# A change to a kernel

A Trainium2 kernel in Tile for eight cores. Each change is traced through the code before it is run; then its result is given, and at the end why.

## The inputs

From the reference program:

~~~python
D_MODEL = 2048
BATCH = 1
SEQ = 256
DEPTH = 1
EPS = 1e-6
D_MIX = D_MODEL
D_CONV = D_MIX // 4
CONV_WIDTH = 31
D_GLA = D_MIX // 2
GLA_HEADS = 4
GLA_DK = D_GLA // 2 // GLA_HEADS
GLA_DV = D_GLA // GLA_HEADS
GLA_KEY = GLA_HEADS * GLA_DK
GLA_RANK = 16
GLA_GATE_NORMALIZER = 16.0
GLA_CHUNK = 64
D_FOX = D_MIX - D_CONV - D_GLA
FOX_HEADS = 4
FOX_DH = D_FOX // FOX_HEADS
FOX_BLOCK = 128
IN_SPLITS = (D_CONV, D_CONV, GLA_KEY, GLA_KEY, D_GLA, D_GLA, GLA_RANK, D_FOX, D_FOX, D_FOX, FOX_HEADS)
D_IN = 2 * D_CONV + 2 * GLA_KEY + 2 * D_GLA + GLA_RANK + 3 * D_FOX + FOX_HEADS
N_GROUPS = 4
EXPERTS_PER_GROUP = 8
D_EXPERT = D_MODEL // 4
TOP_K_INNER = 2
kernel_name = 'hymba_style_conv_gla_fox_hmoe'
_drawn_inputs = setup_float32
def setup_float32(seed: int = 0) -> dict:
    key = jax.random.key(0)
    ks = jax.random.split(key, 24)
    f32 = jnp.float32
    nrm = lambda k, shape, s: jax.random.normal(k, shape, f32) * s
    L = DEPTH
    return {
        'x': nrm(ks[0], (BATCH, SEQ, D_MODEL), 1.0),
        'norm1_g': 1.0 + nrm(ks[1], (L, D_MODEL), 0.02),
        'w_in': nrm(ks[2], (L, D_MODEL, D_IN), D_MODEL ** -0.5),
        'conv_w': nrm(ks[3], (L, CONV_WIDTH, D_CONV), CONV_WIDTH ** -0.5),
        'conv_b': nrm(ks[4], (L, D_CONV), 0.01),
        'conv_ln_g': 1.0 + nrm(ks[5], (L, D_CONV), 0.02),
        'conv_ln_b': nrm(ks[6], (L, D_CONV), 0.01),
        'gla_w2': nrm(ks[7], (L, GLA_RANK, GLA_KEY), GLA_RANK ** -0.5),
        'gla_b2': nrm(ks[8], (L, GLA_KEY), 0.01),
        'gla_norm_g': 1.0 + nrm(ks[9], (L, GLA_DV), 0.02),
        'fox_f_b': 2.0 + nrm(ks[10], (L, FOX_HEADS), 0.5),
        'w_out': nrm(ks[11], (L, D_MIX, D_MODEL), D_MIX ** -0.5),
        'norm2_g': 1.0 + nrm(ks[12], (L, D_MODEL), 0.02),
        'router_group_w': nrm(ks[13], (L, D_MODEL, N_GROUPS), D_MODEL ** -0.5),
        'router_group_b': nrm(ks[14], (L, N_GROUPS), 0.01),
        'router_expert_w': nrm(ks[15], (L, N_GROUPS, D_MODEL, EXPERTS_PER_GROUP), D_MODEL ** -0.5),
        'router_expert_b': nrm(ks[16], (L, N_GROUPS, EXPERTS_PER_GROUP), 0.01),
        'ffn_w_gate': nrm(ks[17], (L, N_GROUPS, EXPERTS_PER_GROUP, D_MODEL, D_EXPERT), D_MODEL ** -0.5),
        'ffn_w_up': nrm(ks[18], (L, N_GROUPS, EXPERTS_PER_GROUP, D_MODEL, D_EXPERT), D_MODEL ** -0.5),
        'ffn_w_down': nrm(ks[19], (L, N_GROUPS, EXPERTS_PER_GROUP, D_EXPERT, D_MODEL), D_EXPERT ** -0.5),
        'final_norm_g': 1.0 + nrm(ks[20], (D_MODEL,), 0.02),
    }
def setup_float32(seed=0):
    import zlib
    import numpy as np
    out = dict(_drawn_inputs(seed))
    spreads = {}
    factors = {'conv_b': 5.547,
     'conv_ln_g': 17.144,
     'conv_ln_b': 34.989,
     'gla_b2': 24.744,
     'gla_norm_g': 13.041,
     'router_group_b': 14.442,
     'router_expert_b': 14.041,
     'final_norm_g': 8.21,
     'fox_f_b': 3.196,
     'norm2_g': 4.461}
    for name, (base, spread) in spreads.items():
        noise = np.random.default_rng([zlib.crc32(name.encode()), seed]).standard_normal(out[name].shape)
        drawn = base * np.exp(spread * noise) if base else spread * noise
        out[name] = __import__('jax').numpy.asarray(drawn.astype(out[name].dtype))
    for name, factor in factors.items():
        out[name] = (out[name] * factor).astype(out[name].dtype)
    return out
def setup_inputs():
    return {k: jnp.asarray(v).astype(jnp.bfloat16) for k, v in setup_float32(0).items()}
~~~

## The kernel

This version passes the check below. Parts that the changes do not touch are left out, as marked.

~~~python
from contextlib import ExitStack
from concourse import mybir
import concourse.bass as bass
from concourse.replica_groups import get_cc_xor_peer_info
F32 = mybir.dt.float32
F16 = mybir.dt.float16
BF = mybir.dt.bfloat16
I32 = mybir.dt.int32
ALU = mybir.AluOpType
ACTF = mybir.ActivationFunctionType
AX = mybir.AxisListType
ET = mybir.EngineType
EPS = 1e-6
GROUPS = [list(range(8))]
ALL8 = ("core_a", "core_b", "hbm")
BIG = 1e30
CAP = 64
NW, NL = 6, 3
OUTSTANDING = 4
def input_shard_spec():
    ex = (None, ("core_a", "core_b"), "hbm", None, None)
    return {"w_out": (None, ALL8, None), "ffn_w_gate": ex, "ffn_w_up": ex, "ffn_w_down": ex}
def kernel(tc, ins, outs):
    nc = tc.nc
    V, A, G, PE, SP = nc.vector, nc.scalar, nc.gpsimd, nc.tensor, nc.sync
    out = outs[0]
    pid = nc.partition_id()
    role = (pid // 2 + 1) // 2
    def ts2(eng, o, i, s1, s2, op0, op1):
        return eng.tensor_scalar(out=o, in0=i, scalar1=s1, scalar2=s2, op0=op0, op1=op1)
    with ExitStack() as st, nc.allow_low_precision(reason="0/1 sums and fp16 values"):
        cst = st.enter_context(tc.sbuf_pool(name="cst", bufs=1))
# ... lines 33 to 35 left out
        def bank(dt=F32):
            return psp.tile([128, 512 if dt == F32 else 1024], dt, name="bk", tag="bk")
        compute = {e: role for e in (ET.PE, ET.Activation, ET.DVE, ET.Pool)}
        tc.switch_hint(compute, 3, "role")
        mhalf = cst.tile([128, 2], F32, name="mhalf")
        G.memset(mhalf[:], -0.5)
        def dep(a, b, cls):
            a, b = (getattr(x, "ins", x) for x in (a, b))
            tc.add_manual_dep(a, b.name, mybir.DependencyInfo(cls, mybir.DependencyReason.DATA), reason="order")
        def order_after(a, b):
            dep(a, b, mybir.DependencyClass.NoSync)
        def rsq(o):
            return G.tensor_tensor(out=o, in0=o, in1=mhalf[0:o.shape[0], 0:o.shape[1]], op=ALU.pow)
        early = tc.sbuf_pool(name="early", bufs=1)
        ep = early.__enter__()
        xt = ep.tile([128, 2, 2048], BF, name="xt")
        for i in range(2):
            (A if i else SP).dma_start(out=xt[:, i, :], in_=ins["x"][0, i * 128:(i + 1) * 128, :])
        pa = cst.tile([20, 128], BF, name="pa")
        SP.dma_start(out=pa[0:16, :], in_=ins["norm1_g"][0].rearrange("(k p) -> k p", p=128))
        cwa = ep.tile([31, 512], BF, name="cwa")
        w2a = ep.tile([16, 512], BF, name="w2a")
        pb = cst.tile([26, 128], BF, name="pb")
        cvb = cst.tile([1, 512], BF, name="cvb")
        fb = cst.tile([1, 4], BF, name="fb")
        def row_params(names, r0):
            for name, n in names:
                SP.dma_start(out=pb[r0:r0 + n, :], in_=ins[name][0].rearrange("(k p) -> k p", p=128))
                r0 += n
        w0 = ep.tile([128, 16, 256], BF, name="w0")
        w1 = ep.tile([128, 16, 256], BF, name="w1")
        w2 = ep.tile([128, 16, 256], BF, name="w2")
        w3 = ep.tile([128, 8, 16], BF, name="w3")
        win = ins["w_in"][0]
        def snap(v, hi):
            return SP.snap(nc.s_assert_within(v, 0, hi, skip_runtime_bounds_check_because="a function of the core index, in range for all 8"))
        def wl(dst, off, rows=slice(None)):
            n = dst.shape[2]
            SP.dma_start(out=dst, in_=win[rows, bass.ds(snap(off, 5652 - n), n)].rearrange("(k p) c -> p k c", p=128))
        me = SP.partition_id()
        ph, h2 = snap(me % 2, 1), snap(me // 2, 3)
        rr = snap((h2 + 1) // 2, 2)
        fox = snap(rr // 2, 1)
        gla = snap(rr - 2 * fox, 1)
        wl(w3[:], 4096 + 1540 * fox, bass.ds(snap(1024 * ph, 1024), 1024))
        wl(w0[:], 256 * ph + gla * (768 + 256 * ph + 256 * h2) + 4112 * fox)
        SP.dma_start(out=cwa[:], in_=ins["conv_w"][0])
        SP.dma_start(out=pa[16:20, :], in_=ins["gla_b2"][0].rearrange("(k p) -> k p", p=128))
        SP.dma_start(out=w2a[:], in_=ins["gla_w2"][0])
        g2w = ep.tile([2, 1024], BF, name="g2w")
# ... lines 86 to 93 left out
        wo = mid.tile([128, 2, 2048], BF, name="wo", tag="m8", bufs=3)
        SP.dma_start(out=wo[:], in_=ins["w_out"][0].rearrange("(k p) c -> p k c", p=128))
        wrg = cst.tile([128, 2, 32], BF, name="wrg")
        wre = cst.tile([128, 4, 2, 64], BF, name="wre")
        rbb = cst.tile([32, 36], BF, name="rbb")
        g2r = cst.tile([128, 2, 8], BF, name="g2r")
        fgb = cst.tile([128, 512], BF, name="fgb")
        fgr = cst.tile([4, 512], BF, name="fgr")
# ... lines 102 to 108 left out
        def sdma(o, i):
            d = SP.dma_start(out=o, in_=i)
            if len(hist) >= OUTSTANDING:
                dep(d, hist[-OUTSTANDING], mybir.DependencyClass.Sync)
            hist.append(d)
            if small and len(hist) > 2:
                o, i = small.pop(0)
                SP.dma_start(out=o, in_=i)
        def load_w(t, idx):
            if idx < 8:
                src, c0, width = (wg_d, wu_d)[idx // 4], 0, 512
            else:
                src, c0, width = wd_d, 512 * (idx - 8), 512 if idx < 11 else 256
            step = 1024 // width
            for c in range(0, 512, width):
                for kk in range(4):
                    r0 = 128 * kk + (512 * (idx % 4) if idx < 8 else 0)
                    for e in range(0, 4, step):
                        sdma(t[:, 4 * kk + e:4 * kk + e + step, c:c + width], src[e:e + step, r0:r0 + 128, c0 + c:c0 + c + width].rearrange("e p c -> p e c"))
        W = []
        for idx in range(NW):
            t = wts.tile([128, 16, 512], BF, name="wt", tag="wt")
            load_w(t, idx)
            W.append(t)
        ones = cst.tile([128, 128], F32, name="ones")
        V.memset(ones[:], 1.0)
        idf = cst.tile([128, 128], F32, name="idf")
        G.affine_select(out=idf[:], in_=ones[:], pattern=[[-1, 128]], compare_op=ALU.is_equal, fill=0.0, base=0, channel_multiplier=1)
        idh = cst.tile([128, 128], F16, name="idh")
        V.tensor_copy(idh[:], idf[:])
        idb = cst.tile([128, 128], BF, name="idb")
        V.tensor_copy(idb[:], idf[:])
        pidv = nc.vector.partition_id()
        peh = nc.tensor.partition_id() % 2
        selx = cst.tile([128, 2, 32], BF, name="selx")
        V.memset(selx[:], 0.0)
        for i in range(2):
            V.tensor_copy(selx[:, i, 16 * i:16 * i + 16], idb[:, bass.ds(pidv * 16, 16)])
        sel = cst.tile([128, 2, 32], F16, name="sel")
        V.memset(sel[:], 0.0)
        for i in range(2):
            V.tensor_reduce(out=sel[:, i, 16 * i:16 * i + 16], in_=idf[:].rearrange("p (r a) -> p a r", a=16), axis=AX.X, op=ALU.add)
        tj = cst.tile([128, 32], F32, name="tj")
        V.tensor_reduce(out=tj[:], in_=idf[:].rearrange("p (j t) -> p t j", j=4), axis=AX.X, op=ALU.add)
        zt = cst.tile([128, 512], BF, name="zt")
        G.memset(zt[:], 0.0)
        last_pe = [None]
        def keep_warm(n):
            b = bank()
            for _ in range(n):
                d = PE.matmul(b[:], zt[:, 0:128], zt[:], start=True, stop=True)
                if last_pe[0] is not None:
                    order_after(d, last_pe[0])
                last_pe[0] = d
        selj = cst.tile([4, 4, 32], BF, name="selj")
        V.tensor_copy(selj[:], idb[0:4, 0:4].unsqueeze(2).to_broadcast([4, 4, 32]))
        own = cst.tile([128, 1], F32, name="own")
        V.tensor_reduce(out=own[:], in_=selx[:, 0, :], axis=AX.X, op=ALU.add)
        hT = ep.tile([128, 16, 256], F16, name="hT")
        sq = hT[:].rearrange("p k t -> p (k t)").rearrange("p (i d) -> p i d", i=2)
        ss = cst.tile([128, 2, 2], F32, name="ss")
        rs1 = cst.tile([128, 2], F32, name="rs1")
        dgx = cst.tile([128, 2, 128], F16, name="dgx")
        paf = cst.tile([128, 20], F32, name="paf")
        g1f = paf[:, 0:16]
        keep_warm(20)
        bks = [bank() for _ in range(8)]
        for i in range(2):
# ... lines 177 to 180 left out
            rsq(rs1[:, i:i + 1])
            V.tensor_scalar(out=dgx[:, i, :], in0=idh[:], scalar1=rs1[:, i:i + 1], scalar2=None, op0=ALU.mult)
            if i == 0:
                PE.transpose(bks[7][:].bitcast(BF)[:, 0:20], pa[:], idb[0:20, 0:20])
# ... lines 185 to 187 left out
        cwr = ep.tile([31, 256], BF, name="cwr")
        V.tensor_copy(cwr[:], cwa[:, bass.ds((pidv % 2) * 256, 256)])
        for b in range(8):
            v = bks[b][:].rearrange("p (k t) -> p k t", k=2)
            if b % 2 == 0:
                V.tensor_tensor(out=hT[:, 2 * b:2 * b + 2, :], in0=v, in1=g1f[:, 2 * b:2 * b + 2].unsqueeze(2).to_broadcast([128, 2, 256]), op=ALU.mult)
            else:
                for kk in range(2):
                    A.mul(hT[:, 2 * b + kk, :], v[:, kk, :], g1f[:, 2 * b + kk:2 * b + kk + 1])
        cwT = ep.tile([128, 2, 31], BF, name="cwT")
        bt = bank(BF)
        for c in range(2):
            PE.transpose(bt[:, 32 * c:32 * c + 31], cwr[:, 128 * c:128 * c + 128], idb[0:31, 0:31])
        V.tensor_scalar(out=cwT[:], in0=bt[:, 0:64].rearrange("p (c w) -> p c w", c=2)[:, :, 0:31], scalar1=0.5, scalar2=None, op0=ALU.mult)
        pcf = cst.tile([128, 8], F32, name="pcf")
        pbf = cst.tile([128, 26], F32, name="pbf")
        g2f = pbf[:, 10:26]
        def late_params():
            bt = bank(BF)
            PE.transpose(bt[:, 0:26], pb[:], idb[0:26, 0:26])
            V.tensor_copy(pbf[:], bt[:, 0:26])
        ut = cst.tile([128, 128], F32, name="ut")
        G.affine_select(out=ut[:], in_=ones[:], pattern=[[1, 128]], compare_op=ALU.is_gt, fill=0.0, base=0, channel_multiplier=-1)
        iot = cst.tile([128, 2, 4, 32], F16, name="iot")
        G.iota(iot[:], pattern=[[32, 2], [0, 4], [1, 32]], base=0, channel_multiplier=0, allow_small_or_imprecise_dtypes=True)
        msk = ep.tile([128, 2, 64], F32, name="msk")
# ... lines 214 to 216 left out
        rst = ep.tile([128, 4, 64], F32, name="rst")
        G.memset(rst[:], 1.0)
        G.memset(rst[:, :, 0:1], 0.0)
        one2 = ep.tile([2, 256], F32, name="one2")
        G.memset(one2[:], 1.0)
        one1 = ep.tile([1, 256], F16, name="one1")
        G.memset(one1[:], 1.0)
        mneg = ep.tile([128, 128], BF, name="mneg")
        G.affine_select(out=mneg[:], in_=zt[:, 0:128], pattern=[[-1, 128]], compare_op=ALU.is_ge, fill=-BIG, base=0, channel_multiplier=1)
        rsc = cst.tile([128, 2], F32, name="rsc")
        stt = mid.tile([128, 4], F32, name="stt")
        G.memset(stt[:], 0.0)
        mix = mid.tile([128, 2, 256], F16, name="mix")
        stall = mid.tile([128, 8, 4], F32, name="stall")
        yc = ep.tile([128, 2, 256], F32, name="yc")
        byt = []
        def tok(i):
            return byt[i][:, 0:264].rearrange("p (c n) -> p c n", c=2)
        def proj_cm(dst, w, c0, n):
            for k in range(16):
                PE.matmul(dst, w[:, k, c0:c0 + n], hT[:, k, :], start=(k == 0), stop=(k == 15))
        def proj_tm(dst, w, tiles=range(2)):
            for i in tiles:
                for k in range(16):
                    PE.matmul(dst[:, 256 * i:256 * i + 256], hT[:, k, 128 * i:128 * i + 128], w[:, k, :], start=(k == 0), stop=(k == 15))
        xo = cst.tile([128, 512], BF, name="xo")
        def residual():
            bx = bank()
            for i in range(2):
                for j in range(4):
                    PE.matmul(bx[32 * j:32 * j + 32, :], selx[:, i, :], xt[:, i, 512 * j:512 * j + 512], start=(i == 0), stop=(i == 1), tile_position=(0, 32 * j))
            A.copy(xo[:], bx[:])
            bt = bank(BF)
            for c in range(8):
                last_pe[0] = PE.transpose(bt[:, 2 * c:2 * c + 2], g2w[:, c::8], idb[0:2, 0:2])
            V.tensor_copy(g2r[:], bt[:, 0:16].rearrange("p (c q) -> p q c", c=8))
        qk = ep.tile([128, 3, 256], F16, name="qk")
        ba = bank()
        for c in range(2):
            proj_cm(ba[:, 256 * c:256 * c + 256], w0, 128 * c, 128)
        A.copy(qk[:, 0:2, :], ba[:].rearrange("p (c t) -> p c t", c=2))
        low = ep.tile([16, 2, 256], F32, name="low")
        bl = bank()
        for k in range(8):
            PE.matmul(bl[0:16, 0:256], w3[:, k, :], hT[:, bass.ds(peh * 8 + k, 1), :].rearrange("p o t -> p (o t)"), start=(k == 0), stop=(k == 7))
        A.copy(low[:, 0, :], bl[0:16, 0:256])
        part = mid.tile([128, 4, 2, 512], F16, name="part", tag="m8", bufs=3)
        recv = mid.tile([128, 4, 2, 512], F16, name="recv", tag="m8", bufs=3)
        stc = ExitStack()
        cc = stc.enter_context(tc.collective(replica_groups=GROUPS, shared_outs=[stall[:], recv[:], qk[:, 2, :], low[:, 1, :]], sems=4, stream="st"))
        for arm in tc.SwitchCoreId([ET.Pool], n=128):
            peer = get_cc_xor_peer_info(arm.logical, 1, node_id_4=arm.node_id_4)
            for dst, src in ((qk[:, 2, :], qk[:, 1 - arm.logical % 2, :]), (low[:, 1, :], low[:, 0, :])):
                cc.remote_dma(dst, src, remote_sem=cc.sems[3], pid=peer.peer_pid,
                              routing_id=peer.peer_routing_id, dma_engine_mask=peer.peer_dma_mask)
        cc.wait_inc(cc.sems[3], 2 * peer.peer_dma_mask.bit_count(), acquire=[qk[:, 2, :], low[:, 1, :]])
        def conv_arm():
            byt.extend([bank(), bank()])
            with tc.sbuf_pool(name="c1", bufs=1) as c1:
                dg = c1.tile([128, 2, 31, 130], BF, name="dg")
                for c in range(2):
                    e = V if c == 0 else G
                    e.tensor_tensor(out=dg[:, c, :, 0:128], in0=idb[:].unsqueeze(1).to_broadcast([128, 31, 128]),
                                    in1=cwT[:, c].unsqueeze(2).to_broadcast([128, 31, 128]), op=ALU.mult)
                    e.tensor_scalar(out=dg[:, c, :, 128], in0=cwT[:, c], scalar1=1.0 / 512, scalar2=None, op0=ALU.mult)
                th = c1.tile([128, 2, 256], F32, name="th")
                up = c1.tile([128, 2, 286], F16, name="up")
                V.memset(up[:, :, 0:30], 0.0)
                cbr = c1.tile([1, 2, 132], F32, name="cbr")
                V.tensor_copy(cbr[:, :, 0:128], cvb[:, bass.ds((pidv % 2) * 256, 256)].rearrange("o (c n) -> o c n", c=2))
                V.tensor_reduce(out=cbr[:, :, 128], in_=cbr[:, :, 0:128], axis=AX.X, op=ALU.add)
                V.tensor_scalar(out=cbr[:, :, 128], in0=cbr[:, :, 128], scalar1=1.0 / 512, scalar2=None, op0=ALU.mult)
                for c in range(2):
                    bg = bank()
                    proj_cm(bg[:, 0:256], w1, 128 * c, 128)
                    A.activation(th[:, c], bg[:, 0:256], ACTF.Tanh, scale=0.5)
                    V.scalar_tensor_tensor(out=up[:, c, 30:286], in0=th[:, c], scalar=1.0, in1=ba[:, 256 * c:256 * c + 256], op0=ALU.add, op1=ALU.mult)
                late_params()
                for n in range(2):
                    V.tensor_scalar(out=pcf[:, 2 * n:2 * n + 2], in0=pbf[:, bass.ds(4 * n + (pidv % 2) * 2, 2)], scalar1=0.5, scalar2=None, op0=ALU.mult)
                for c in range(2):
                    for i in range(2):
                        o = byt[i][:, 132 * c:132 * c + 129]
                        for w in range(31):
                            PE.matmul(o, up[:, c, 128 * i + w:128 * i + w + 128], dg[:, c, w, 0:129], start=(w == 0), stop=False)
                        last_pe[0] = PE.matmul(o, ones[0:1, :], cbr[:, c, 0:129], start=False, stop=True)
                        if c == 1:
                            V.tensor_reduce(out=stt[:, 2 * i:2 * i + 1], in_=tok(i)[:, :, 128], axis=AX.X, op=ALU.add)
                            A.activation(yc[:, i].rearrange("p (c n) -> p c n", c=2), tok(i)[:, :, 0:128], ACTF.Square, scale=512 ** -0.5, accum_out=stt[:, 2 * i + 1:2 * i + 2])
                residual()
                keep_warm(16)
        def conv_end():
            with tc.sbuf_pool(name="c2", bufs=1) as c2:
                s4 = c2.tile([128, 2, 2], F32, name="s4")
                V.tensor_reduce(out=s4[:].rearrange("p i s -> p (i s)"), in_=stall[:].rearrange("p r f -> p f r"), axis=AX.X, op=ALU.add)
                m2 = c2.tile([128, 2], F32, name="m2")
# ... lines 313 to 316 left out
                ynt = c2.tile([128, 2, 256], F16, name="ynt")
                bt = [bank(F16), bank(F16)]
                for i in range(2):
                    ts2(V, ynt[:, i].rearrange("p (c n) -> p c n", c=2), tok(i)[:, :, 0:128], s4[:, i, 0:1], m2[:, i:i + 1], ALU.subtract, ALU.mult)
                    for c in range(2):
                        PE.transpose(bt[c][:, 128 * i:128 * i + 128], ynt[:, i, 128 * c:128 * c + 128], idh[:])
                keep_warm(4)
                ysg = c2.tile([128, 2, 256], F32, name="ysg")
                tanh = lambda c: A.activation(ysg[:, c], bt[c][:, 0:256], ACTF.Tanh, scale=pcf[:, c:c + 1], bias=pcf[:, 2 + c:3 + c])
# ... lines 326 to 329 left out
        def gla_arm():
            with tc.sbuf_pool(name="gl", bufs=1) as gl:
                alt = gl.tile([16, 256], F16, name="alt")
                bz = bank()
                w2g = gl.tile([16, 128], BF, name="w2g")
                V.tensor_copy(w2g[:], w2a[:, bass.ds((pidv + 2) % 4 * 128, 128)])
                V.tensor_copy(pcf[:, 0:1], paf[:, bass.ds(16 + (pidv + 2) % 4, 1)])
                bv_ = bank()
                proj_tm(bv_, w1, (0,))
# ... lines 339 to 344 left out
                za = gl.tile([128, 256], F32, name="za")
                zm = gl.tile([128, 256], F32, name="zm")
# ... lines 347 to 351 left out
                cum = gl.tile([128, 4, 64], F32, name="cum")
                V.tensor_tensor_scan(cum[:].rearrange("p n c -> p (n c)"), rst[:].rearrange("p n c -> p (n c)"), zm[:], 0.0, ALU.mult, ALU.add)
                ec = gl.tile([128, 4, 64], F32, name="ec")
                ei = gl.tile([128, 4, 64], F32, name="ei")
                ke = gl.tile([128, 4, 64], F32, name="ke")
# ... lines 357 to 361 left out
                qd = gl.tile([128, 256], F32, name="qd")
                ki = gl.tile([128, 256], F32, name="ki")
                ked = gl.tile([128, 256], F16, name="ked")
                par = pidv % 2
                kT = qk[:, bass.ds(2 - par, 1), :].rearrange("p o t -> p (o t)")
                V.tensor_tensor(out=ked[:], in0=kT, in1=fl(ke), op=ALU.mult)
                V.tensor_tensor(out=ki[:], in0=kT, in1=fl(ei), op=ALU.mult)
                V.scalar_tensor_tensor(out=qd[:], in0=qk[:, bass.ds(par * 2, 1), :].rearrange("p o t -> p (o t)"), scalar=128 ** -0.5, in1=fl(ec), op0=ALU.mult, op1=ALU.mult)
                late_params()
                vt = gl.tile([128, 2, 256], F16, name="vt")
# ... lines 372 to 375 left out
                ket = gl.tile([128, 2, 128], F16, name="ket")
# ... lines 377 to 380 left out
                att = gl.tile([128, 2, 128], F16, name="att")
                V.tensor_tensor(out=att[:], in0=bat[:, 0:256].rearrange("p (i c) -> p i c", i=2),
                                in1=msk[:].rearrange("p b c -> p (b c)").unsqueeze(1).to_broadcast([128, 2, 128]), op=ALU.mult)
                S = [None]
                for n in range(3):
# ... lines 386 to 388 left out
                    s = gl.tile([128, 256], F32, name=f"s{n}")
# ... lines 390 to 395 left out
                gs = gl.tile([128, 2, 256], F32, name="gs")
# ... lines 397 to 399 left out
                osq = gl.tile([128, 2, 256], F32, name="osq")
                bo = [bank(), bank()]
                bss = bank()
                for c in range(2):
                    for i in range(2):
                        o0 = 128 * i
                        PE.matmul(bo[c][:, o0:o0 + 128], vt[:, i, 128 * c:128 * c + 128], att[:, i, :], start=True, stop=True)
                        for b in range(2):
                            n = 2 * i + b
                            if n == 0:
                                continue
                            PE.matmul(bo[c][:, o0 + 64 * b:o0 + 64 * b + 64], S[n][:, 128 * c:128 * c + 128], qd[:, 64 * n:64 * n + 64],
                                      start=False, stop=True, skip_group_check=True)
                    V.scalar_tensor_tensor(out=mix[:, c], in0=gs[:, c], scalar=pbf[:, 8 + c:9 + c], in1=bo[c][:, 0:256], op0=ALU.mult, op1=ALU.mult)
                    A.activation(osq[:, c], bo[c][:, 0:256], ACTF.Square, scale=1.0 / 16)
                for i in range(2):
                    for c in range(2):
                        PE.matmul(bss[:, i:i + 1], osq[:, c, 128 * i:128 * i + 128], ones[:, 0:1], start=(c == 0), stop=(c == 1))
                ts2(V, rsc[:], bss[:, 0:2], EPS, 4.0, ALU.add, ALU.mult)
                rsq(rsc[:])
        def fox_arm():
            with tc.sbuf_pool(name="fx", bufs=1) as fx:
                hsel = fx.tile([2, 2, 128], F32, name="hsel")
                V.tensor_copy(hsel[:], idf[0:2, 0:2].unsqueeze(2).to_broadcast([2, 2, 128]))
                bkk, bvv = bank(), bank()
                fb2 = fx.tile([1, 2], BF, name="fb2")
                V.tensor_copy(fb2[:], fb[:, bass.ds((pidv % 2) * 2, 2)])
                bf_ = bank()
                proj_cm(bkk[:, 0:256], w1, 0, 128)
                fsel = fx.tile([16, 2], F32, name="fsel")
                V.tensor_copy(fsel[:], idf[0:16, bass.ds(pidv % 2 * 2 + 12, 2)])
                fs = fx.tile([16, 256], F32, name="fs")
                V.tensor_tensor(out=fs[:], in0=low[:, 0, :], in1=low[:, 1, :], op=ALU.add)
                PE.matmul(bf_[0:2, 0:256], fsel[:], fs[:], start=True, stop=False)
                PE.matmul(bf_[0:2, 0:256], fb2[:], one1[:], start=False, stop=True)
                fa = fx.tile([2, 256], F32, name="fa")
                fm = fx.tile([2, 256], F32, name="fm")
                A.activation(fa[:], bf_[0:2, 0:256], ACTF.Abs)
                V.tensor_scalar(out=fm[:], in0=bf_[0:2, 0:256], scalar1=0.0, scalar2=None, op0=ALU.min)
                A.activation(fa[:], fa[:], ACTF.Exp, scale=-1.0)
                A.activation(fa[:], fa[:], ACTF.Ln, bias=1.0)
                V.tensor_tensor(out=fm[:], in0=fa[:], in1=fm[:], op=ALU.subtract)
                nF = fx.tile([2, 256], F32, name="nF")
                V.tensor_tensor_scan(nF[:], one2[:], fm[:], 0.0, ALU.mult, ALU.add)
                proj_cm(bkk[:, 256:512], w1, 128, 128)
                proj_tm(bvv, w2)
                kT = fx.tile([128, 2, 256], F16, name="kT")
                V.tensor_scalar(out=kT[:], in0=bkk[:].rearrange("p (c t) -> p c t", c=2), scalar1=128 ** -0.5, scalar2=None, op0=ALU.mult)
                scs = {}
                for i in range(2):
                    n = 128 * (i + 1)
                    sc = bank()
                    for h in range(2):
                        o0 = n * h
                        PE.matmul(sc[:, o0:o0 + n], qk[:, h, 128 * i:128 * i + 128], kT[:, h, 0:n], start=True, stop=False)
                        PE.matmul(sc[:, o0 + n - 128:o0 + n], idb[:], mneg[:], start=False, stop=False, skip_group_check=True)
                        PE.matmul(sc[:, o0:o0 + n], hsel[:, h, :], nF[:, 0:n], start=False, stop=True)
                        scs[h, i] = sc[:, o0:o0 + n]
                late_params()
                phs = {}
                for i in range(2):
                    n = 128 * (i + 1)
                    for h in range(2):
                        mx = fx.tile([128, 1], F32, name=f"mx{h}{i}")
                        V.tensor_reduce(out=mx[:], in_=scs[h, i], axis=AX.X, op=ALU.max, negate=True)
                        pe_ = fx.tile([128, 256], F32, name=f"pe{h}{i}")
                        sm = fx.tile([128, 1], F32, name=f"sm{h}{i}")
                        A.activation(pe_[:, 0:n], scs[h, i], ACTF.Exp, bias=mx[:], accum_out=sm[:])
                        V.reciprocal(sm[:], sm[:])
                        p_ = fx.tile([128, 256], F16, name=f"ph{h}{i}")
                        V.tensor_scalar(out=p_[:, 0:n], in0=pe_[:, 0:n], scalar1=sm[:], scalar2=None, op0=ALU.mult)
                        phs[h, i] = p_
                vt = fx.tile([128, 2, 256], F16, name="vt")
                A.copy(vt[:], bvv[:].rearrange("p (i e) -> p i e", i=2))
                bp = bank(F16)
                blk = {}
                for h in range(2):
                    for i in range(2):
                        for j in range(i + 1):
                            nb = len(blk)
                            PE.transpose(bp[:, 128 * nb:128 * nb + 128], phs[h, i][:, 128 * j:128 * j + 128], idh[:])
                            blk[h, i, j] = nb
                pT = fx.tile([128, 6, 128], F16, name="pT")
                V.tensor_copy(pT[:], bp[:, 0:768].rearrange("p (n t) -> p n t", n=6))
                bo = bank()
                for h in range(2):
                    for i in range(2):
                        for j in range(i + 1):
                            PE.matmul(bo[:, 256 * h + 128 * i:256 * h + 128 * i + 128], vt[:, j, 128 * h:128 * h + 128], pT[:, blk[h, i, j], :],
                                      start=(j == 0), stop=(j == i))
                    V.tensor_copy(mix[:, h], bo[:, 256 * h:256 * h + 256])
        wr = cst.tile([128, 16, 36], F32, name="wr")
        def router_weights(after):
            g2q = g2r[:].rearrange("p q c -> p (q c)")
            srcs = [(0, 4, wrg[:])] + [(4 + 8 * g, 8, wre[:, g]) for g in range(4)]
            for c, n, src in srcs:
                d = G.tensor_tensor(out=wr[:, :, c:c + n], in0=src.rearrange("p q (c e) -> p (q c) e", c=8), in1=g2q.unsqueeze(2).to_broadcast([128, 16, n]), op=ALU.mult)
                dep(d, after, mybir.DependencyClass.Sync)
        def stats_exchange():
            inc = cc.remote_dma_broadcast_einops(stall[:], stt[:], remote_sem=cc.sems[0], repeat="R p f -> S p R f")
            cc.wait_inc(cc.sems[0], inc, acquire=[stall[:]])
        def project_out(scaled):
            for half in range(2):
                for j in (2 * half, 2 * half + 1):
                    for i in range(2):
                        b = bank()
                        for kt in range(2):
                            PE.matmul(b[:], mix[:, kt, 128 * i:128 * i + 128], wo[:, kt, 512 * j:512 * j + 512], start=(kt == 0), stop=(kt == 1))
                        if i == 0 and scaled:
                            last_v = V.tensor_scalar(out=part[:, j, i, :], in0=b[:], scalar1=rsc[:, 0:1], scalar2=None, op0=ALU.mult)
                        elif i == 0:
                            last_v = V.tensor_copy(part[:, j, i, :], b[:])
                        elif scaled:
                            A.mul(part[:, j, i, :], b[:], rsc[:, 1:2])
                        else:
                            A.copy(part[:, j, i, :], b[:])
                fl = lambda t: t[:, 2 * half:2 * half + 2].rearrange("p j i f -> p (j i f)")
                inc = cc.remote_dma_broadcast_einops(fl(recv), fl(part), remote_sem=cc.sems[1 + half], rearrange="R (S a) x -> S (R a) x", sizes=dict(a=16))
                cc.wait_inc(cc.sems[1 + half], inc, acquire=[recv[:, 2 * half:2 * half + 2]])
            router_weights(last_v)
        for r in tc.Switch(compute, 3, hint="role"):
            if r == 0:
                conv_arm()
                stats_exchange()
                conv_end()
            else:
                stats_exchange()
                (gla_arm if r == 1 else fox_arm)()
                residual()
            project_out(r == 1)
        stc.close()
        early.__exit__(None, None, None)
        def alltoall(dst, src, stream):
            with tc.collective(replica_groups=GROUPS, shared_outs=[dst], sems=1, stream=stream) as cc:
                inc = cc.remote_dma_broadcast_einops(dst, src, remote_sem=cc.sems[0], rearrange="R (S a) x -> S (R a) x", sizes=dict(a=16))
                cc.wait_inc(cc.sems[0], inc, acquire=[dst])
        def allgather(dst, src, stream):
            with tc.collective(replica_groups=GROUPS, shared_outs=[dst], sems=1, stream=stream) as cc:
                inc = cc.remote_dma_broadcast_einops(dst, src, remote_sem=cc.sems[0], repeat="R (i a) d -> S (R a) i d", sizes=dict(a=16))
                cc.wait_inc(cc.sems[0], inc, acquire=[dst])
        keep_warm(16)
        b = bank()
        order_after(PE.matmul(b[:], selj[:].rearrange("q j t -> q (j t)"), fgr[:], start=True, stop=True), last_pe[0])
        A.copy(fgb[:], b[:])
        late = st.enter_context(tc.sbuf_pool(name="late", bufs=1, reuse_waits="tile"))
        for idx in range(NW, NW + NL):
            t = late.tile([128, 16, 512], BF, name=f"wl{idx}")
            load_w(t, idx)
            W.append(t)
        x1f = late.tile([128, 512], F32, name="x1f")
        x1h = late.tile([128, 512], F16, name="x1h")
        xT = late.tile([128, 8, 64], F32, name="xT")
        scr = xT[:].rearrange("p c t -> p (c t)")
        ssj = late.tile([128, 1], F32, name="ssj")
# ... lines 554 to 556 left out
        for half in range(2):
            for i in range(2):
                for j in (2 * half, 2 * half + 1):
                    PE.matmul(b[32 * j:32 * j + 32, :], sel[:, i, :], recv[:, j, i, :], start=False, stop=(i == 1), tile_position=(0, 32 * j))
        keep_warm(5)
        V.tensor_copy(x1f[:], b[:])
        A.copy(x1h[:], b[:])
        A.activation(scr, b[:], ACTF.Square, scale=2048 ** -0.5, accum_out=ssj[:])
        rx = mid.tile([128, 8, 512], F16, name="rx", tag="m8", bufs=3)
        def gather_rows(dst, src, stream):
            with tc.collective(replica_groups=GROUPS, shared_outs=[dst], sems=1, stream=stream) as cc:
                inc = cc.remote_dma_broadcast_einops(dst, src, remote_sem=cc.sems[0], repeat="R (q a) f -> S (R a) q f", sizes=dict(a=16))
                cc.wait_inc(cc.sems[0], inc, acquire=[dst])
        gather_rows(rx[:], x1h[:], "ag")
        NM = 40
        meta = late.tile([32, NM], F32, name="meta")
        G.memset(meta[:], 0.0)
        cols = idf[:].rearrange("p (q b t) -> p b q t", q=2, b=2)
        for h in range(2):
# ... lines 576 to 580 left out
            (A.copy if h else V.tensor_copy)(xT[:, 4 * h:4 * h + 4], bt[:, 0:256].rearrange("p (c t) -> p c t", c=4))
        bl = bank()
        PE.matmul(bl[0:32, 36:37], tj[:], ssj[:], start=True, stop=True)
        rstd = meta[:, 36:37]
        ts2(V, rstd, bl[0:32, 36:37], EPS, None, ALU.add, ALU.bypass)
        rsq(rstd)
        bl = bank()
        for c in range(8):
            for q in range(2):
                PE.matmul(bl[32 * q:32 * q + 32, 0:36], xT[:, c, 32 * q:32 * q + 32], wr[:, 8 * q + c, :], start=(c == 0), stop=(c == 7), tile_position=(0, 32 * q))
        lj = late.tile([64, 36], F32, name="lj")
        V.tensor_copy(lj[:], bl[0:64, 0:36])
        bl = bank()
        PE.matmul(bl[0:32, 0:36], tj[0:64, :], lj[:], start=True, stop=True)
        keep_warm(22)
        lg = late.tile([32, 36], F32, name="lg")
        V.scalar_tensor_tensor(out=lg[:], in0=bl[0:32, 0:36], scalar=rstd, in1=rbb[:], op0=ALU.mult, op1=ALU.add)
        sm = late.tile([32, 16], F32, name="smr")
        V.tensor_reduce(out=sm[:, 0:1], in_=lg[:, 0:4], axis=AX.X, op=ALU.max)
        gp = late.tile([32, 4], F32, name="gp")
        ts2(V, gp[:], lg[:, 0:4], sm[:, 0:1], -BIG, ALU.is_lt, ALU.mult)
        ge = late.tile([32, 4], F32, name="ge")
        ts2(V, sm[:, 5:6], sm[:, 0:1], -1.0, None, ALU.mult, ALU.bypass)
        A.activation(ge[:], lg[:, 0:4], ACTF.Exp, bias=sm[:, 5:6], accum_out=sm[:, 1:2])
        el = late.tile([32, 4, 8], F32, name="el")
        V.tensor_tensor(out=el[:], in0=lg[:, 4:36].rearrange("p (g e) -> p g e", g=4), in1=gp[:].unsqueeze(2).to_broadcast([32, 4, 8]), op=ALU.add)
        elf = el[:].rearrange("p g e -> p (g e)")
        t8 = late.tile([32, 8], F32, name="t8")
        V.max(t8[:], elf)
        ts2(V, sm[:, 2:3], t8[:, 0:1], -1.0, None, ALU.mult, ALU.bypass)
        ee = late.tile([32, 32], F32, name="ee")
        A.activation(ee[:], elf, ACTF.Exp, bias=sm[:, 2:3])
# ... lines 613 to 615 left out
        V.scalar_tensor_tensor(out=ee[:], in0=elf, scalar=t8[:, 1:2], in1=ee[:], op0=ALU.is_ge, op1=ALU.mult)
        V.tensor_scalar(out=meta[:, 0:32], in0=ee[:], scalar1=sm[:, 4:5], scalar2=None, op0=ALU.mult)
        rm = late.tile([128, 2, NM], F32, name="rm")
        allgather(rm[:], meta[:], "agm")
        cw = late.tile([128, 2, 4], F32, name="cw")
        mk = late.tile([128, 2, 4], F32, name="mk")
        V.tensor_scalar(out=mk[:], in0=rm[:, :, bass.ds(pidv * 4, 4)], scalar1=0.0, scalar2=None, op0=ALU.is_gt)
        bp = bank()
        PE.matmul(bp[:, 0:8], ut[:], mk[:].rearrange("p i e -> p (i e)"), start=True, stop=True)
        PE.matmul(bp[:, 4:8], ones[:], mk[:, 0, :], start=False, stop=True, skip_group_check=True)
        V.tensor_copy(cw[:], rm[:, :, bass.ds(pidv * 4, 4)])
        bc = bank()
        PE.matmul(bc[0:1, 0:8], ones[:, 0:1], mk[:].rearrange("p i e -> p (i e)"), start=True, stop=True)
        keep_warm(4)
        pos = late.tile([128, 2, 4], F32, name="pos")
        ts2(V, pos[:], mk[:], -1024.0, 1024.0, ALU.mult, ALU.add)
        V.tensor_tensor(out=pos[:], in0=pos[:], in1=bp[:, 0:8].rearrange("p (i e) -> p i e", i=2), op=ALU.add)
        oh = late.tile([128, 2, 2, 4, 32], F16, name="oh")
        ohr = late.tile([128, 2, 256], F16, name="ohr")
        for i in range(2):
            V.tensor_tensor(out=oh[:, i], in0=iot[:], in1=pos[:, i, :].unsqueeze(1).unsqueeze(3).to_broadcast([128, 2, 4, 32]), op=ALU.is_equal)
            V.tensor_scalar(out=ohr[:, i, :], in0=oh[:, i].rearrange("p a e s -> p (a e s)"), scalar1=rm[:, i, 36:37], scalar2=None, op0=ALU.mult)
        xg = part[:].rearrange("p j i f -> p (j i f)").rearrange("p (k n) -> p k n", k=16)
        for q in range(8):
# ... lines 640 to 650 left out
        cmx = late.tile([1, 6], F32, name="cmx")
        cov = late.tile([1, 1], I32, name="cov")
        V.tensor_reduce(out=cmx[:, 0:4], in_=bc[0:1, 0:8].rearrange("p (i e) -> p e i", i=2), axis=AX.X, op=ALU.add)
        V.tensor_reduce(out=cmx[:, 4:5], in_=cmx[:, 0:4], axis=AX.X, op=ALU.max)
        V.tensor_scalar(out=cov[:], in0=cmx[:, 4:5], scalar1=float(CAP), scalar2=None, op0=ALU.is_gt)
        ov_engines = (ET.PE, ET.Activation, ET.DVE, ET.Pool, ET.SP)
        over = nc.values_load(cov[0:1, 0:1], engines=list(ov_engines), min_val=0, max_val=1)
# ... lines 658 to 660 left out
        ohT = late.tile([128, 2, 2, 128], F16, name="ohT")
# ... lines 662 to 671 left out
        for idx in range(NW + NL, 12):
            t = wts.tile([128, 16, 512], BF, name="wt", tag="wt")
# ... lines 674 to 680 left out
        hT = late.tile([128, 2, 4, 128], F16, name="hTe")
        bt = bank(F16)
        for p in range(2):
            sg = tmp.tile([128, 512], F32, name="sg", tag="sg")
            A.activation(sg[:], bg[p][:], ACTF.Silu)
            h = tmp.tile([128, 512], F16, name="hh", tag="hh")
            V.tensor_tensor(out=h[:], in0=sg[:], in1=bu[p][:], op=ALU.mult)
            for fc in range(4):
                PE.transpose(bt[:, 512 * p + 128 * fc:512 * p + 128 * fc + 128], h[:, 128 * fc:128 * fc + 128], idh[:])
            keep_warm(4 if p == 0 else 2)
            (A.copy if p else V.tensor_copy)(hT[:, p].rearrange("f c s -> f (c s)"), bt[:, 512 * p:512 * p + 512])
        def overflow():
            with tc.sbuf_pool(name="ovp", bufs=1) as op:
                ha = part[:].rearrange("p j i f -> p (j i f)").rearrange("p (m t) -> p m t", m=16)
                dg = op.tile([128, 2, 128], F16, name="dg")
                cwo = op.tile([128, 2, 4], F16, name="cwo")
                mo = op.tile([128, 2, 4], F32, name="mo")
                V.tensor_scalar(out=mo[:], in0=pos[:], scalar1=float(CAP), scalar2=None, op0=ALU.is_ge)
                V.tensor_tensor(out=cwo[:], in0=mo[:], in1=cw[:], op=ALU.mult)
                for i in range(2):
                    V.tensor_scalar(out=dg[:, i, :], in0=idh[:], scalar1=rm[:, i, 36:37], scalar2=None, op0=ALU.mult)
                for k in range(16):
                    b = bank()
                    for i in range(2):
                        PE.matmul(b[:, 128 * i:128 * i + 128], rx[:, 2 * (k // 4) + i, 128 * (k % 4):128 * (k % 4) + 128], dg[:, i, :], start=True, stop=True)
                    V.tensor_scalar(out=xa[:, k, :], in0=b[:, 0:256], scalar1=g2f[:, k:k + 1], scalar2=None, op0=ALU.mult)
                for e in range(4):
                    bcw = bank()
                    for i in range(2):
                        PE.matmul(bcw[:, 128 * i:128 * i + 128], cwo[:, i, e:e + 1].to_broadcast([128, 128]), idh[:], start=True, stop=True)
                    cb = op.tile([128, 256], F32, name="cb", tag="cb")
                    V.tensor_copy(cb[:], bcw[:, 0:256])
                    acc = []
                    for src in (wg_d, wu_d):
                        bb = [bank() for _ in range(2)]
                        for half in range(2):
                            for fc in range(2):
                                for kq in range(4):
                                    wp = tmp.tile([128, 4, 128], BF, name="wp", tag="hh")
# ... lines 720 to 725 left out
                    for half in range(2):
                        so = tmp.tile([128, 2, 256], F32, name="so", tag="sg")
# ... lines 728 to 730 left out
                for j in range(4):
                    bb = [bank() for _ in range(2)]
                    for m in range(16):
                        wp = tmp.tile([128, 512], BF, name="wq", tag="hh")
# ... lines 735 to 740 left out
        xa = wts.tile([128, 16, 256], F16, name="xa", tag="wt")
        zall = wts.tile([128, 8, 512], F16, name="zall", tag="wt")
        rf = late.tile([32, 2], F32, name="rf")
        rfa = late.tile([128, 2, 1], F32, name="rfa")
        late_w = late.tile([1, 1], BF, name="late_w")
        ss2 = late.tile([128, 2], F32, name="ss2")
        G.memset(ss2[:], 0.0)
        junk = late.tile([128, 2, 1], F32, name="junk")
        warm = late.tile([1, 1], F32, name="warm")
        ccs = []
        def send(dst, src, n, **pattern):
            cc = ccs[0]
            inc = cc.remote_dma_broadcast_einops(dst, src, remote_sem=cc.sems[n], sizes=dict(a=16), **pattern)
            cc.wait_inc(cc.sems[n], inc, acquire=[dst])
        chunks = [(0, 0, 512), (1, 0, 512), (2, 0, 512), (3, 0, 256), (3, 256, 256)]
        def gather_chunk(js, n):
            send(zall[:, 2 * js[0]:2 * js[-1] + 2, :], x1h[32 * js[0]:32 * js[-1] + 32, :], n, repeat="R (q a) d -> S (R a) q d")
        def reduce_chunk(js, c0, w):
            bz = bank()
            r, c = slice(32 * js[0], 32 * js[-1] + 32), slice(c0, c0 + w)
            for i in range(2):
                for j in js:
                    d = PE.matmul(bz[32 * j:32 * j + 32, 0:w], sel[:, i, :], recv[:, j, i, c], start=(i == 0), stop=(i == 1), tile_position=(0, 32 * j))
                    order_after(d, last_pe[0])
            acc = ss2[r, c0 // 256:c0 // 256 + 1]
            def square(on_act=True):
                if on_act:
                    return A.activation(scr[r, c], bz[r, 0:w], ACTF.Square, scale=2048 ** -0.5, accum_out=acc)
                z = tmp.tile([128, 512], F32, name="z", tag="sg")
                V.tensor_copy(z[r, 0:w], bz[r, 0:w])
                return V.scalar_tensor_tensor(out=scr[r, c], in0=z[r, 0:w], scalar=1.0 / 2048, in1=z[r, 0:w], op0=ALU.mult, op1=ALU.mult, accum_out=acc)
            def gain():
                return V.tensor_tensor(out=x1h[r, c], in0=bz[r, 0:w], in1=fgb[r, c], op=ALU.mult)
            return square, gain
        def finish():
            A.activation(warm[:], ones[0:1, 0:1], ACTF.Sqrt)
# ... lines 777 to 779 left out
            def up(n, fcs=range(4)):
                j, c0, w = chunks[n]
                if n not in ups:
                    ups[n] = [bank(), bank()]
                for fc in fcs:
                    for p in range(2):
                        for e in range(4):
                            PE.matmul(ups[n][p][32 * e:32 * e + 32, 0:w], hT[:, p, fc, 32 * e:32 * e + 32], W[8 + j][:, 4 * fc + e, c0:c0 + w],
                                      start=(fc == 0), stop=(fc == 3), tile_position=(0, 32 * e))
            def evac(n):
                w = chunks[n][2]
                ys[n] = []
                for p in range(2):
                    y = tmp.tile([128, 512], F16, name="ysb", tag=f"ysb{p}")
                    (V.tensor_copy if p and n == end else A.copy)(y[:, 0:w], ups[n][p][:, 0:w])
                    ys[n].append(y)
            def scatter(n):
# ... lines 797 to 801 left out
                for i in range(2):
                    on_act = i == 1 and n == end
                    for p in range(2):
                        last_pe[0] = PE.matmul(bs[i][:, 0:w], ohT[:, p, i, :], ys[n][p][:, 0:w], start=(p == 0 and not on_act), stop=(p == 1))
                    if on_act:
                        A.copy(part[:, j, i, c], bs[i][:, 0:w])
# ... lines 808 to 833 left out
            for c0 in (0, 256):
                square, gain = reduce_chunk((3,), c0, 256)
                square()
                rest.append(gain)
            bl = bank()
            for n in range(2):
                PE.matmul(bl[0:32, 0:1], tj[:], ss2[:, n:n + 1], start=(n == 0), stop=(n == 1))
            rf_op = ts2(V, rf[:, 0:1], bl[0:32, 0:1], EPS, None, ALU.add, ALU.bypass)
            send(rfa[:], rf[:, 0:1], 6, repeat="R (i a) d -> S (R a) i d")
            for gain in rest:
# ... lines 844 to 850 left out
            for i, j0, j1 in pieces:
# ... lines 852 to 854 left out
                else:
                    V.tensor_scalar(out=dst, in0=src, scalar1=rfa[:, i], scalar2=None, op0=ALU.mult)
            for i, j0, j1 in pieces:
                on_sp = not i and j0 < 2
# ... lines 859 to 861 left out
        with tc.collective(replica_groups=GROUPS, shared_outs=[recv[:], zall[:], rfa[:], junk[:]], sems=9, stream="fin") as cc:
            ccs.append(cc)
            for r in tc.Switch({e: over for e in ov_engines}, 2, hint="over"):
                if r == 0:
                    V.tensor_scalar(out=rx[:], in0=rx[:], scalar1=own[:], scalar2=None, op0=ALU.mult)
                else:
                    overflow()
                finish()
~~~

## The check

Each version is built for the chip and then run in the instruction-level simulator with its race detector on. The run must end, and the outputs must be finite and agree with the reference within bounds. A version can fail by a data race, a semaphore race, a deadlock, NaN or inf, wrong values, a read of memory that it has not written, or a refusal by the build. The simulator fills memory that was never written with NaN and refuses most reads of bytes that still belong to an earlier tile. Tile gives a tile its slot at its first write; tiles of one tag take their slots in the order in which the code first writes them, while other ready work may be reordered; a deadlock over slots is found when the kernel is built. The race detector takes semaphore waits and drains, with what follows from them, as order. Queue order serves between TensorE's matmuls and transposes, except in the row-tile case below; on another engine it does not order a compute instruction's write after an earlier compute instruction's read, whatever the distance. It also counts as data races, when nothing orders them, two engines on one PSUM bank and 32-partition quadrant, reads included; two matmuls from different row tiles of one tiling mode into one bank and quadrant; and two Pool instructions in which different Q7 cores both read or both write the same 16 partitions, the cores being counted from each operand's start partition. A wait on an engine's compute instruction covers its earlier compute instructions. Most reads of SBUF or PSUM bytes last written under another tensor's name are refused, padding included.

## Change 1, to the kernel above

~~~diff
--- before.py
+++ after.py
@@ -139,7 +139,6 @@
         idb = cst.tile([128, 128], BF, name="idb")
         V.tensor_copy(idb[:], idf[:])
         pidv = nc.vector.partition_id()
-        peh = nc.tensor.partition_id() % 2
         selx = cst.tile([128, 2, 32], BF, name="selx")
         V.memset(selx[:], 0.0)
         for i in range(2):
@@ -258,7 +257,7 @@
         low = ep.tile([16, 2, 256], F32, name="low")
         bl = bank()
         for k in range(8):
-            PE.matmul(bl[0:16, 0:256], w3[:, k, :], hT[:, bass.ds(peh * 8 + k, 1), :].rearrange("p o t -> p (o t)"), start=(k == 0), stop=(k == 7))
+            PE.matmul(bl[0:16, 0:256], w3[:, k, :], hT[:, bass.ds(pid % 2 * 8 + k, 1), :].rearrange("p o t -> p (o t)"), start=(k == 0), stop=(k == 7))
         A.copy(low[:, 0, :], bl[0:16, 0:256])
         part = mid.tile([128, 4, 2, 512], F16, name="part", tag="m8", bufs=3)
         recv = mid.tile([128, 4, 2, 512], F16, name="recv", tag="m8", bufs=3)
@@ -415,6 +414,7 @@
                 for i in range(2):
                     for c in range(2):
                         PE.matmul(bss[:, i:i + 1], osq[:, c, 128 * i:128 * i + 128], ones[:, 0:1], start=(c == 0), stop=(c == 1))
+                keep_warm(10)
                 ts2(V, rsc[:], bss[:, 0:2], EPS, 4.0, ALU.add, ALU.mult)
                 rsq(rsc[:])
         def fox_arm():
@@ -456,6 +456,7 @@
                         PE.matmul(sc[:, o0:o0 + n], hsel[:, h, :], nF[:, 0:n], start=False, stop=True)
                         scs[h, i] = sc[:, o0:o0 + n]
                 late_params()
+                keep_warm(6)
                 phs = {}
                 for i in range(2):
                     n = 128 * (i + 1)
@@ -479,6 +480,7 @@
                             nb = len(blk)
                             PE.transpose(bp[:, 128 * nb:128 * nb + 128], phs[h, i][:, 128 * j:128 * j + 128], idh[:])
                             blk[h, i, j] = nb
+                keep_warm(3)
                 pT = fx.tile([128, 6, 128], F16, name="pT")
                 V.tensor_copy(pT[:], bp[:, 0:768].rearrange("p (n t) -> p n t", n=6))
                 bo = bank()
@@ -516,8 +518,9 @@
                 fl = lambda t: t[:, 2 * half:2 * half + 2].rearrange("p j i f -> p (j i f)")
                 inc = cc.remote_dma_broadcast_einops(fl(recv), fl(part), remote_sem=cc.sems[1 + half], rearrange="R (S a) x -> S (R a) x", sizes=dict(a=16))
                 cc.wait_inc(cc.sems[1 + half], inc, acquire=[recv[:, 2 * half:2 * half + 2]])
-            router_weights(last_v)
+            return last_v
         for r in tc.Switch(compute, 3, hint="role"):
+            last_pe[0] = None
             if r == 0:
                 conv_arm()
                 stats_exchange()
@@ -525,8 +528,10 @@
             else:
                 stats_exchange()
                 (gla_arm if r == 1 else fox_arm)()
+            last_v = project_out(r == 1)
+            if r:
                 residual()
-            project_out(r == 1)
+            router_weights(last_v)
         stc.close()
         early.__exit__(None, None, None)
         def alltoall(dst, src, stream):
~~~

### Trace

1. The diff, hunk by hunk.
   - `peh` is removed.
   - The `bl` projection indexes `hT` with `pid % 2 * 8 + k`.
   - The GLA arm gains `keep_warm(10)` after the `bss` matmuls (tag `bk`).
   - The FoX arm gains `keep_warm(6)` after `late_params()`.
   - The FoX arm gains `keep_warm(3)` after the `bp` transposes.
   - `project_out` returns `last_v` instead of calling `router_weights`.
   - Each Switch arm starts with `last_pe[0] = None`.
   - For r = 1 and 2, `residual()` follows `project_out`, then comes `router_weights(last_v)`. It touches `xo`, `g2r`, `xt`, `g2w`, `selx`, `idb` and two banks. No semaphore or shape changes.

2. Does the index pick the same rows? Precedence gives `((pid % 2) * 8) + k`. Core 0: 0, 4, 7 for k = 0, 4, 7. Core 1: 8, 12, 15. Core 6 equals core 0. `hT` has 16 rows, so 15 is inside. `w3` takes rows from `1024 * ph`, with `ph` from `me % 2`, so weights and activations still match. Can PE hold `pid`? `role` is built from it and handed to `ET.PE` in `compute`, so a PE form already exists. No other printed line names `peh`.

3. Are the new matmuls legal? `PE.matmul(b[:], zt[:, 0:128], zt[:], start=True, stop=True)` has 128 contraction rows, 128 output partitions and 512 fp32 columns, exactly one 2 KiB bank. `zt` is a `cst` tile written by `G.memset(zt[:], 0.0)` before the Switch. Trips 1, 5 and 10 overwrite one bank with zeros and use one full row tile, so TensorE order serves.

4. Could a warm-up clear an open sum? The Trainium skill's PSUM page says a first matmul clears written-bits over its own bank and the quadrants it writes. The warm-up has its own `bank()` tile, while `bss`, `sc` and `bp` are separate live tiles. In GLA the `bss` groups have stopped; in FoX each `sc` range ends with `stop=True`. The cleared region holds only the warm-up's tile.

5. Can the extra banks exhaust the slots? The pool's line is left out, but `bks = [bank() for _ in range(8)]` names eight banks, so eight likely exist. FoX at `keep_warm(6)` still needs `bvv`, `sc0` and `sc1`; `late_params` needs its `bt` until V copies it. One more, and `ba`, written before the Switch and read in arm 0, make six. `bkk` and `bf_` have only earlier readers. At `keep_warm(3)`, `bvv` and `bp` may be live, plus older `sc` banks whose Exp must precede the transposes. GLA has `ba`, `bo[0]`, `bo[1]`, `bss` and the new one; gla_arm is partly left out, but the printed readers of `bo` precede or are independent of the warm-up. The readers of these banks do not need the warm-up's bank, so this yields delay, not a cycle.

6. Does a reused bank meet a reader on another engine? The skill says two engines on one bank and quadrant collide. A warm-up bank has no V or A accessor; earlier occupants' reads are accessors upon which Tile's release depends. The next occupant's first writer is TensorE.

7. Does `last_pe` cross arms? At r = 0 it is None; `conv_arm` sets it at the `cbr` matmul and then in `residual()`, at a transpose, before its `keep_warm(16)`. At r = 1 the first of ten warm-ups takes no edge, trips 2 to 10 chain, and `residual` replaces it with a transpose. At r = 2 the value is reset, so no edge points into arm 1. After the Switch it is arm 2's last `residual` transpose, set there before the change too, so the following `keep_warm(16)` keeps the same form of edge.

8. Is `g2r` written before `router_weights`? Arms 1 and 2: `residual` copies `bt` to `g2r`, then the Pool multiply reads it. Arm 0: `conv_arm` ran `residual` earlier. `last_v` is set in every arm: j = 0, 1, 2, 3 each set it at i = 0, scaled or not. The Sync edge stays within its arm.

9. Does the moved `residual` outlive its inputs? It reads `xt` and `g2w` from `early`, closed after the Switch; `selx` and `idb` are in `cst`. It uses nothing from `gl` or `fx`. `xo` is filled before the code after the Switch.

10. Could Pool wait in a circle? Pool sends and waits on `cc.sems[1]` and `cc.sems[2]`, then runs `router_weights`, which needs V's copy of `g2r`. That needs PE transposes, `g2w` and `idb`, none needing `recv` or Pool work after the waits. Peers' sends need their `part`, and nothing of this core's `router_weights`. No edge returns to `router_weights`.

11. Nothing found fails. The riskiest new access is Pool's read of `g2r` after the moved `residual`; `V.tensor_copy(g2r[:], ...)` now precedes `router_weights(last_v)` in every arm. Remaining doubt lies in the `pid` expression on PE and the left-out bank lines. The forecast is a pass.

Verdict before the run: it passes the check (chance of passing: 85 in 100).

### Result

The version passed the check.

## Why change 1 passed

A near version deadlocked:

~~~text
concourse.bass_interp.DeadlockException: Deadlock detected!
Core 0, ins I-736, BassTileSwitchBlock from kernel.py::522 deadlocked waiting for instruction I-1270, InstMatmult from kernel.py::250 to start in instruction I-736
Core 0, ins I-736, BassTileSwitchBlock from kernel.py::522 deadlocked waiting for instruction I-992, InstMatmult from kernel.py::158 to start in instruction I-736
Core 0, ins I-1507, BassTilePoolBoundary (release boundary of pool early) from kernel.py::534 deadlocked waiting for instruction I-746, InstTensorScalarPtr from kernel.py::280 to complete in instruction I-1507
[cut]
~~~

From that version to this one:

~~~diff
--- before.py
+++ after.py
@@ -519,6 +519,7 @@
                 inc = cc.remote_dma_broadcast_einops(fl(recv), fl(part), remote_sem=cc.sems[1 + half], rearrange="R (S a) x -> S (R a) x", sizes=dict(a=16))
                 cc.wait_inc(cc.sems[1 + half], inc, acquire=[recv[:, 2 * half:2 * half + 2]])
-            router_weights(last_v)
+            return last_v
         for r in tc.Switch(compute, 3, hint="role"):
+            last_pe[0] = None
             if r == 0:
                 conv_arm()
@@ -528,7 +529,8 @@
                 stats_exchange()
                 (gla_arm if r == 1 else fox_arm)()
-            project_out(r == 1)
+            last_v = project_out(r == 1)
             if r:
                 residual()
+            router_weights(last_v)
         stc.close()
         early.__exit__(None, None, None)
~~~

The fragile point is `last_pe[0]`, a Python value that outlives each Switch arm while the kernel is traced. `keep_warm` orders each of its matmuls after it with `order_after(d, last_pe[0])`, unless it is None. The new `keep_warm(10)` and `keep_warm(6)` stand in arms 1 and 2. Without a reset, arm 1's first warm-up would follow arm 0's last warm-up matmul (by the printed lines, from `keep_warm(4)` in `conv_end`; the later matmuls of `project_out` do not set `last_pe`), and arm 2's would follow the transpose in arm 1's `residual()`. Both predecessors lie inside the same Switch, so by the message the Switch block waits for its own contents to start. `last_pe[0] = None` at the head of each arm removes both edges.

The near version lacks that line. Its message has the Switch block waiting for two instructions "to start in instruction I-736": I-1270, the `residual` transpose, and I-992, the warm-up matmul. These are the kinds of instruction left in `last_pe` by arms 1 and 0; which arm each belongs to is read from the code, since the message prints only lines. The release of pool early is then likely stuck behind the Switch. The rule comes from the code and the message.

The older kernel had no `keep_warm` in the printed lines of arms 1 and 2, so nothing printed there took a foreign edge.

The near version also called `router_weights` before `residual()` wrote `g2r` in arms 1 and 2. Moving the call after `residual()` cures that; its failure alone was not run.

On a chip. No chip run of this version is shown, and a pass in the simulator leaves that open.

The trace in hindsight. Step 7 decided it: it followed `last_pe` through the three arms and closed the edge with the reset. Step 11 nevertheless named the `g2r` read as the riskiest access; the near run shows the cross-arm edge being met first.

Step 10 is false where it says "Pool sends and waits on `cc.sems[1]` and `cc.sems[2]`": `cc.wait_inc` by default executes nothing and holds no engine; later accesses of the acquired part of `recv` wait for the count. Its finding of no circle stands.

Step 5's bank count rests partly on the left-out pool line and the left-out writes of `bks`; the pass settles that the added banks cause no deadlock, and that the `pid` index on TensorE is accepted.

To carry over. When a helper that chains instructions through a Python variable is newly called inside Switch arms, trace the variable's value into each arm and check that no order edge names an instruction of another arm; when a producer is moved later in an arm, check that its reader moves behind it.
